# A change to a kernel

A Trainium2 kernel in raw Bass. Each change is traced through the code before it is run; then its result is given, and at the end why.

## The inputs

From the reference program:

~~~python
D_MODEL = 1024
BATCH = 1
SEQ = 512
DEPTH = 2
N_MIXERS = 2
N_A_LAYERS = (DEPTH + 1) // 2
N_B_LAYERS = DEPTH // 2
DIL_CONFIGS = ((128, 1), (512, 4), (2048, 16))
N_GROUPS = len(DIL_CONFIGS)
A_HEADS = 8
A_HEAD_DIM = 128
A_WIDTH = A_HEADS * A_HEAD_DIM
A_QKV_COLS = 3 * N_GROUPS * A_WIDTH
B_HEADS = 8
Q_LORA = 256
KV_LORA = 128
NOPE_DIM = 128
ROPE_DIM = 64
V_DIM = 128
QK_DIM = NOPE_DIM + ROPE_DIM
B_IN_COLS = Q_LORA + KV_LORA + ROPE_DIM
D_FF = 4 * D_MODEL
ROPE_THETA = 10000.0
EPS = 1e-6
Q_BLOCK = 128
NEG_FILL = -1e30
POOL_WINDOWS = (2, 4, 8, 16)
N_POOL_GROUPS = 4
POOL_GROUP_DIM = D_MODEL // 16
POOL_WIDTH = N_POOL_GROUPS * POOL_GROUP_DIM
HEAD_DIM = 64
N_Q_HEADS = D_MODEL // 128
N_KV_HEADS = 2
GROUP = N_Q_HEADS // N_KV_HEADS
Q_WIDTH = N_Q_HEADS * HEAD_DIM
KV_WIDTH = N_KV_HEADS * HEAD_DIM
WINDOW = 128
ROT_DIM = HEAD_DIM // 4
ROPE_THETA_2 = 500000.0
CONV_WIDTH = D_MODEL // 4
CONV_K = 3
N_BRANCHES = 3
FFN_K = 3
ALPHA = (2 * DEPTH) ** 0.25
def setup_inputs(seed=0):
    out = dict(first_inputs(seed))
    for name, value in second_inputs(seed + 1).items():
        if name != "x":
            out[name + "_2"] = value
    return out
def setup_inputs(seed=0):
    import zlib
    import numpy as np
    out = dict(_drawn_inputs(seed))
    spreads = {}
    factors = {'a_q_gain': 6.308,
     'a_k_gain': 5.762,
     'b_q_a_gain': 8.0,
     'b_kv_a_gain': 2.864,
     'b_q_gain': 8.0,
     'b_k_gain': 8.0,
     'pool_scale_2': 2.824,
     'attn_sinks_2': 59.568}
    for name, (base, spread) in spreads.items():
        noise = np.random.default_rng([zlib.crc32(name.encode()), seed]).standard_normal(out[name].shape)
        drawn = base * np.exp(spread * noise) if base else spread * noise
        out[name] = __import__('jax').numpy.asarray(drawn.astype(out[name].dtype))
    for name, factor in factors.items():
        out[name] = (out[name] * factor).astype(out[name].dtype)
    return out
~~~

## The kernel

This version passes the check below. Parts that the changes do not touch are left out, as marked.

~~~python
from contextlib import ExitStack, contextmanager
import numpy as np
import concourse.bass as bass
from concourse import mybir
F32 = mybir.dt.float32
F32R = mybir.dt.float32r
BF16 = mybir.dt.bfloat16
I32 = mybir.dt.int32
ALU = mybir.AluOpType
ACT = mybir.ActivationFunctionType
AX_X = mybir.AxisListType.X
P = 128
S = 512
D = 1024
KT = D // P
SLAB = 1024
SLOTS = 4
FIRST_LOW = 3
FREE = 4
NHF = 3
NSQ = 4
A_HEADS, A_GROUPS = 8, 3
B_HEADS = 8
D_FF = 4096
D_FF2 = ((8 * D // 3 + 127) // 128) * 128
UP_SETS = D_FF2 // P // 2
DEPTH2 = 2
ALPHA = float((2 * 2) ** 0.25)
A_SCALE = 128.0 ** -0.5
B_SCALE = 192.0 ** -0.5
H_SCALE = 64.0 ** -0.5
NEG = -1e30
TWO_PI = 6.283185307179586
ROUND = 12582912.0
C_IDENT, C_ONES, C_MEAN, C_ROT, C_HALF, C_SWAP = (P * n for n in range(6))
C_EPS6 = 6 * P
C_EPS5, C_FREQ, C_ISROT, C_NOTROT = (C_EPS6 + n for n in range(1, 5))
N_CONST = C_EPS6 + 6
P_MIX, P_FFN, P_AQK, P_BQA, P_BKVA = 0, 16, 32, 38, 40
P_BQN, P_BQR, P_BKN, P_BKR = 41, 42, 43, 44
P_BQK = 45
N_PAR = 46
L_POOL, L_CONV, L_LN1G, L_LN1B, L_LN2G, L_LN2B, L_SINK = 0, 2, 8, 16, 24, 32, 40
L_TAPS = 48
N_LPAR = L_TAPS + 3 * 4 * UP_SETS
L_MIX = N_LPAR
# ... lines 47 to 52 stand in the diff
    for pair in range(1, M_STEPS // M_PER):
        if j == m_round_at(pair) + lag:
            return pair
H_PARTS = ((0, 3), (3, 4), (7, 4))
H_STEPS = 16
HALVES = (slice(0, 256), slice(256, 512))
GATE_LEAD = 14
H_LAYER = dict(slab=120, group=38, split=4 + 8 + 8 + 2 * UP_SETS + 8, att=16, hl=1, sq=16, ln=2, ts=2, up=UP_SETS)
class Pos:
    def __init__(self, n, terms=()):
        self.n, self.terms = n, tuple(terms)
    def __add__(self, k):
        return Pos(self.n + k, self.terms)
    def inside(self, per, i):
        return Pos(self.n, self.terms + ((per, i),)) if per else self
    def times(self, k):
        return Pos(self.n * k, [(per * k, i) for per, i in self.terms])
    def value(self, k=0):
        v = self.n + k
        for per, i in self.terms:
            v = i * per + v
        return v
    def mod(self, m):
        assert all(per % m == 0 for per, _ in self.terms), (m, self.n)
        return self.n % m
    def div(self, m):
        assert all(per % m == 0 for per, _ in self.terms), (m, self.n)
        return Pos(self.n // m, [(per // m, i) for per, i in self.terms])
class Counts:
    NAMES = ("slab", "group", "split", "sq", "qk", "att", "ts", "hl", "ln", "up", "pre")
    def __init__(self):
        self.at = {name: Pos(0) for name in self.NAMES}
    def take(self, name, k=1):
        at = self.at[name]
        self.at[name] = at + k
        return at
    @contextmanager
    def stage(self, **adds):
        start = dict(self.at)
        yield
        for name in self.NAMES:
            went = self.at[name].n - start[name].n
            assert went in (0, adds.get(name, 0)), (name, went, adds)
            self.at[name] = start[name] + adds.get(name, 0)
    @contextmanager
    def loop(self, eng, runs, adds):
        start = dict(self.at)
        with eng.Fori(0, runs) as i:
            for name in self.NAMES:
                self.at[name] = start[name].inside(adds.get(name, 0), i)
            with self.stage(**adds):
                yield i
        for name in self.NAMES:
            self.at[name] = start[name] + runs * adds.get(name, 0)
def turns(c, runs, adds):
    for i in range(runs):
        with c.stage(**adds):
            yield i
def staggered(steps, lags, *pieces):
    for j in range(steps + max(lags)):
        for lag, piece in zip(lags, pieces):
            if 0 <= j - lag < steps:
                piece(j - lag)
def gate_tiles_at(i):
    return 2 if i < 2 else 1 if i < H_STEPS else 0
def add_waits(eng, sem, pos, k=0):
    if pos.terms or pos.n + k > 0:
        eng.wait_ge(sem, pos.value(k))
def block_program(nc, n_slabs, x_in, weights, consts, tables, masks_a, swaps_a, gains, table_h, layer_in, posn, out):
    with ExitStack() as ctx:
        def sb(name, shape, dt=F32):
            return ctx.enter_context(nc.sbuf_tensor(name, shape, dt))
        def sem(name):
            return ctx.enter_context(nc.semaphore(name))
        XT = sb("XT", [P, KT, S])
        HH = sb("HH", [P, KT, S], F32R)
        HL = sb("HL", [P, KT, S], F32R)
# ... lines 130 to 140 left out
        def tiles(at, n=1):
# ... lines 142 to 147 left out
        tab = tiles3(0, 4)
# ... lines 149 to 157 left out
        xg, t1, t2 = tiles(15), tiles(16), tiles(17)
# ... lines 159 to 161 left out
        relu = tiles3(18, 2)
        prob = tuple(tiles(18 + n) for n in range(6)) + tuple(
            arena[:, 42 * S + 256 + n * S:42 * S + 256 + (n + 1) * S] for n in range(2))
        pT = tiles3(16, 2)
        own = col[:, 0:32]
        st_both, st_other, st_least, st_gap, st_exp, st_weight = (
            xg[:, a:b] for a, b in ((0, 128), (128, 160), (160, 176), (176, 208), (208, 240), (240, 256)))
        qk = tiles3(24, 12)
        vA = tiles(36, 4).rearrange("p (t s) -> p t s", s=512)
        vB = arena[:, 40 * S:42 * S + 256].rearrange("p (t s) -> p t s", s=256)
        lat = tiles3(24, 4)
        msq = tiles3(28, 4)
        kR = tiles(32)
        m_in = tuple(tiles3(at, 5) for at in (33, 24))
        m_sq = tiles3(4, 5)
        kr_hi, kr_lo = HH[:, 3, :], HH[:, 4:6, :]
        qr2 = (HL[:, 3:5, :], HL[:, 5:7, :])
        vM2 = tuple(tiles(at, 2).rearrange("p (t s) -> p t s", s=256) for at in (40, 9))
        rs_k = (tiles3(13, 2), tiles3(23, 20)[:, 0:20:19, :])
        smM, pTM = tuple(tiles(18 + n) for n in range(3)), tiles3(21, 2)
        cosH, sinH = tiles(0), tiles(1)
        invc = tiles3(2, 2)
        mask_h = arena[:, 4 * S:4 * S + 256]
        posf = tiles(22)
        ang, red = tiles(23), tiles(24)
        UP = 16 + S
        u = arena[:, 5 * S:5 * S + 2 * UP].rearrange("p (n s) -> p n s", s=UP)
        wsum = arena[:, 8 * S:8 * S + 2 * UP].rearrange("p (n s) -> p n s", s=UP)
        pooled = tiles3(11, 2)
        mg = tiles3(5, 8)
        ycv = tiles3(5, 8)
        hfH = tiles3(13, NHF)
        xc, gb = tiles3(16, 2), tiles3(18, 2)
        sg = tiles3(16, 4)
        silu = tiles3(16, 2)
        gc, cy = tiles3(20, 2), tiles3(22, 2)
        sqH = tiles3(20, 4)
        CP = 2 + S
        cx = arena[:, 24 * S:24 * S + 2 * CP].rearrange("p (n s) -> p n s", s=CP)
        qh = tiles3(27, 5)
        kzH = tiles3(32, 2)
        vzH = tiles(34, 2).rearrange("p (h t s) -> p h t s", h=2, s=P)
        vtH = tiles(36)
        smH = tiles3(36, 3)
        out_raw = tiles(41)
        smH3 = tuple(tiles(36 + n) for n in range(3))
        pTH = tiles3(39, 2)
        rsH, dsq = tiles(37), tiles(38)
        sq8 = tuple(tiles(at) for at in (20, 21, 22, 23, 21, 13, 14, 15))
        t1H, t2H = tiles(40), tiles(41)
        ps = ctx.enter_context(nc.psum_tensor("ps", [P, 8, S], F32))
        psf = ps[:, :, :].rearrange("p b s -> p (b s)")
        x_load = [sem(f"x_load{n}") for n in range(4)]
        const_load, gain_load, out_done = sem("const_load"), sem("gain_load"), sem("out_done")
        q_first, warm_ready = sem("q_first"), sem("warm_ready")
        table_load, mask_load = sem("table_load"), sem("mask_load")
        table_h_load, layer_load = sem("table_h_load"), sem("layer_load")
        w_load = [sem(f"w_load{i}") for i in range(SLOTS)]
        w_hi, w_used = sem("w_hi"), sem("w_used")
        w_lo = [sem(f"w_lo{i}") for i in range(SLOTS)]
        w_first = sem("w_first")
        acc_free = [sem("acc_free0"), sem("acc_free1")]
        split_src, split_hi, split_done = sem("split_src"), sem("split_hi"), sem("split_done")
        sq_ready, sq_used = sem("sq_ready"), sem("sq_used")
        sq_low, qk_kept, ones_ready = sem("sq_low"), sem("qk_kept"), sem("ones_ready")
        ts_ready = sem("ts_ready")
        pre_ready = sem("pre_ready")
        rs_ready, qk_done = sem("rs_ready"), sem("qk_done")
        att_s, att_m, att_e, att_n = sem("att_s"), sem("att_m"), sem("att_e"), sem("att_n")
        ap_s, ap_m, ap_e, ap_x, ap_g, ap_w = (sem(f"ap_{n}") for n in "smexgw")
        ap_n, ap_t, ap_c, ap_v, ap_o, ap_h = (sem(f"ap_{n}") for n in "ntcvoh")
# ... lines 233 to 238 stand in the diff
        ang_ready, trig_ready = sem("ang_ready"), sem("trig_ready")
        pool_ready, mix_done, mix_taken = sem("pool_ready"), sem("mix_done"), sem("mix_taken")
        low_done = sem("low_done")
        kq_ready, rot_done, qh_done = sem("kq_ready"), sem("rot_done"), sem("qh_done")
        gate_ready = sem("gate_ready")
        vt_ready, vt_turned = sem("vt_ready"), sem("vt_turned")
        h_ready = sem("h_ready")
        ln_half, ln_mean, ln_x, ln_tile = sem("ln_half"), sem("ln_mean"), sem("ln_x"), sem("ln_tile")
        ln_rest, ln_off, ln_ms, ln_dsq = sem("ln_rest"), sem("ln_off"), sem("ln_ms"), sem("ln_dsq")
        ln_var, x_final = sem("ln_var"), sem("x_final")
        ln_last, ln_sum, sq_half = sem("ln_last"), sem("ln_sum"), sem("sq_half")
        off_ready, centred = sem("off_ready"), sem("centred")
        rs_half, src_half, hi_half = sem("rs_half"), sem("src_half"), sem("hi_half")
        dve_held, pe_held = sem("dve_held"), sem("pe_held")
        y_ready, silu_ready = sem("y_ready"), sem("silu_ready")
        block = ctx.enter_context(nc.Block())
        def held(eng, sem):
            eng.sem_inc(sem, 1)
        def bank(g, n):
            return ps[:, 4 * g.mod(2) + n, :]
        def flat(g, at, n):
            base = 4 * S * g.mod(2) + at
            return psf[:, base:base + n]
        def h_bank(g, at):
            return (4 * g.mod(2) + at) % 8
        def h_scores(g, j, h, w):
            return ps[:, h_bank(g, 4 + j % 2), h * w:(h + 1) * w]
        def h_turned(g, at, n):
            base = h_bank(g, 6) * S + at
            return psf[:, base:base + n]
        def h_out(g):
            base = h_bank(g, 7) * S
            return psf[:, base:base + P]
        def a_window(i):
            return (64, 192) if i == 0 else (0, 192) if i == 3 else (0, 256)
        def a_steps(hd):
            for unit in range(4):
                for half in range(2):
                    layout, i = 1 - unit // 2, 2 * (unit % 2) + half
                    first, width = a_window(i) if layout else (0, 256)
                    yield unit, half, layout, i, first, width
        def a_stat(layout, i, hd, kind):
            at = 16 * layout + 4 * i + 2 * hd + kind
            return own[:, at:at + 1]
        def a_out(g, hd):
            return bank(g, 2 + hd)
        def m_scores(j):
            return ps[:, (0, 4, 1)[j % 3], :]
        def q_scale(j):
            return col[:, 8 + j % 16:9 + j % 16]
        def q_scales(pair):
            at = 8 + M_PER * (pair % 2)
            return col[:, at:at + M_PER]
        def m_out(j):
            return ps[:, 3 + 4 * (j % 2), 0:P]
        def wait_set_free(eng, g):
            eng.wait_ge(acc_free[g.mod(2)], g.div(2).times(FREE).value(FREE))
        def wait_taken(eng, g, parts=FREE):
            eng.wait_ge(acc_free[g.mod(2)], g.div(2).times(FREE).value(FREE + parts))
        def wait_used(eng, slab):
            eng.wait_ge(w_used, slab.value(1 + SLOTS))
        @block.sync
        def _(sp):
            def x_piece(n):
                sp.dma_start(XT[:, 2 * n:2 * n + 2, :], x_in[:, 2 * n:2 * n + 2, :]).then_inc(x_load[n], 16)
            def first_slab(n):
                sp.dma_start(raw[:, n, :], weights[n]).then_inc(w_load[n], 16)
            x_piece(0)
            first_slab(0)
            x_piece(1)
            first_slab(1)
            first_slab(2)
            x_piece(2)
            x_piece(3)
            first_slab(3)
            sp.wait_ge(w_first, FIRST_LOW)
            with sp.Fori(1, n_slabs // SLOTS) as i:
                for n in range(SLOTS):
                    sp.wait_ge(w_hi, i * SLOTS + (n + 1 - SLOTS))
                    sp.dma_start(raw[:, n, :], weights[i * SLOTS + n]).then_inc(w_load[n], 16)
            for n in range(n_slabs - n_slabs % SLOTS, n_slabs):
                sp.wait_ge(w_hi, n + 1 - SLOTS)
                sp.dma_start(raw[:, n % SLOTS, :], weights[n]).then_inc(w_load[n % SLOTS], 16)
            pieces = ((0, 2), (2, 4), (4, 6), (6, 7), (7, 8))
            for a, b in pieces:
                sp.wait_ge(x_final, 2 * DEPTH2 * KT - KT + b)
                sp.dma_start(out[:, a:b, :], XT[:, a:b, :]).then_inc(out_done, 16)
# ... lines 326 to 331 stand in the diff
                    pool.dma_start(tab, tables).then_inc(table_load, 16)
                if slab == 2 * SLOTS:
                    pool.dma_start(mask_a, masks_a).then_inc(mask_load, 16)
# ... lines 335 to 340 stand in the diff
            act_f = nc.scalar.activation
            def log_and_exp():
                nc.scalar.preload_act_table_set("natural_log_exp_and_others")
            def high_part(s, w=SLAB):
                n = s.mod(SLOTS)
                act.wait_ge(w_load[n], s.div(SLOTS).times(16).value(16))
                act.wait_ge(w_used, s.value(1))
                act_f(wh[:, n, 0:w], raw[:, n, 0:w], ACT.Copy)
            def less_high_part(s, w=SLAB):
                n = s.mod(SLOTS)
                act_f(wl[:, n, 0:w], raw[:, n, 0:w], ACT.Identity, scale=-1.0).then_inc(w_hi, 1)
            def high_parts(first, k, widths=(SLAB,)):
                for j in range(k):
                    w = widths[j % len(widths)]
                    high_part(first + j, w)
                    less_high_part(first + j, w)
            def set_of(nslab, between=None, at=0, done=0):
                g, s = c.take("group"), c.take("slab", nslab)
                if done:
                    high_parts(s + (SLOTS + done), nslab - done)
                elif between is not None:
                    high_parts(s + SLOTS, at)
                    between()
                    high_parts(s + (SLOTS + at), nslab - at)
                else:
                    high_parts(s + SLOTS, nslab)
                return g, s + (nslab - 1)
            def write_high(dst, src, s):
                act.wait_ge(split_src, s.value(1))
                act_f(dst, src, ACT.Copy).then_inc(split_hi, 1)
            def first_norm(gain):
                n, s, second = c.take("sq", KT), c.take("split", KT), c.take("split", KT)
                g = c.take("group") + 2
                c.take("pre")
                c.take("ts")
                def raw_high(t):
                    act.wait_ge(x_load[t // 2], 16)
                    gained_high(gain, t)
                def square(t):
                    act_f(sq_first[:, t, :], XT[:, t, :], ACT.Square).then_inc(sq_ready, 1)
                def first_high(slab):
                    act.wait_ge(w_load[slab], 16)
                    act.wait_ge(w_used, slab + 1)
                    act_f(wh[:, slab, :], raw[:, slab, :], ACT.Copy).then_inc(w_hi, 1)
                act.wait_ge(gain_load, 16)
                raw_high(0)
                raw_high(1)
                first_high(0)
                raw_high(2)
                raw_high(3)
                first_high(1)
                first_high(2)
                raw_high(4)
                raw_high(5)
                square(0)
                square(1)
                high_parts(Pos(3), 1)
                raw_high(6)
                raw_high(7)
                square(2)
                square(3)
                high_parts(Pos(4), 1)
                for t in range(4, KT):
                    square(t)
                act.wait_ge(const_load, 16)
                act_f(ones_r[:, :], ones, ACT.Copy).then_inc(ones_ready, 1)
                act.wait_ge(sq_used, n.value(KT))
                act_f(rs_first, bank(g, 0), ACT.Ln, scale=1.0 / D, bias=cst[:, C_EPS6:C_EPS6 + 1])
                act.drain()
                act_f(rs_first, rs_first, ACT.Exp, scale=-0.5).then_inc(ts_ready, 1)
                high_parts(Pos(5), 1)
# ... lines 412 to 415 left out
            def a_first(second):
                g, s, n = c.take("group"), c.take("slab", 4), c.take("sq", 4)
# ... lines 418 to 484 left out
            def a_next(g, n, q):
                here, s = c.take("group"), c.take("slab", 4)
# ... lines 487 to 507 left out
            def a_finish(pair, g):
                here, s = c.take("group"), c.take("slab", 4)
# ... lines 510 to 522 left out
            def a_pair(pair, before, second):
# ... lines 524 to 538 left out
                g, s = c.take("group"), c.take("slab", 2)
# ... lines 540 to 582 left out
            g, s = c.take("group"), c.take("slab", 4)
# ... lines 584 to 599 left out
            m0, a = c.take("slab", 8), c.take("att", M_STEPS)
            high_parts(m0 + 3, 1, (512,))
            def m_next(k):
                high_parts(m0 + (SLOTS + k), 1, ((768, 512)[k % 2] if SLOTS + k < 8 else SLAB,))
# ... lines 604 to 606 left out
            def m_copies(b, n, first, pair):
                return act_f(m_in[pair % 2][:, first:first + n, :], ps[:, b:b + n, :], ACT.Copy)
            def m_gained(b, n, first, pair, gain):
                return act_f(m_in[pair % 2][:, first:first + n, :], ps[:, b:b + n, :], ACT.Identity,
# ... lines 611 to 630 left out
            m_gained(3, 1, 2, 0, P_BQR).then_inc(mp_gained, 1)
# ... lines 632 to 635 left out
            wait_used(act, m0)
# ... lines 637 to 639 left out
            wait_used(act, m0 + 1)
# ... lines 641 to 644 left out
            def m_round(j):
                pair = m_at(j, 1)
                if pair:
                    act.wait_ge(mp_proj, 3 * pair - 1)
                    m_gained(6, 1, 2, pair, P_BQR).then_inc(mp_gained, 1)
                    m_gained(5, 1, 0, pair, P_BQK)
                    m_squares(5, 2, 0, 2).then_inc(mp_free, 1)
                pair = m_at(j, 2)
# ... lines 653 to 657 left out
                pair = m_at(j, 3)
# ... lines 659 to 663 left out
                pair = m_at(j, 4)
                if pair:
                    m_query_scale(5, pair)
                pair = m_at(j, 5)
                if pair:
                    m_key_scale(5, pair)
                pair = m_at(j, 7)
                if pair:
                    wait_used(act, m0 + (2 * pair + 1))
# ... lines 673 to 701 left out
            def closing(nslab, beta, end=False):
                g, s, gl = c.take("group"), c.take("slab", nslab) + SLOTS, c.take("group")
# ... lines 704 to 775 left out
            for layer in turns(c, DEPTH2, H_LAYER):
# ... lines 777 to 801 left out
                gate, s = c.take("group"), c.take("slab", 4)
# ... lines 803 to 881 left out
        def _(pe):
# ... lines 883 to 892 left out
            def slab_set(nslab, per_slab, body, between=None, at=1, inside=None):
                g, s = c.take("group"), c.take("slab", nslab)
# ... lines 895 to 1024 left out
                    op.then_inc(ap_o, 1)
            def a_finish(g, pair, kt):
                if not 1 <= kt <= 5:
                    return
                for unit in (2 * kt - 2, 2 * kt - 1):
                    if unit >= 2:
                        a_output(g, pair, unit - 2)
                    if unit < 8:
                        a_turn(g, pair, unit)
            def a_pair(pair, ready, again, between, before):
                q = c.take("qk", 12)
                c.take("sq", 12)
                finish = (lambda kt: a_finish(before, pair - 1, kt)) if pair else None
                g0 = features(4, HH, HL, ready, inside=finish, between=between, at=2)
                g1 = features(4, HH, HL, again, inside=lambda kt: a_sums(g0, 3 * pair, kt))
                g2 = features(4, HH, HL, nothing, inside=lambda kt: a_sums(g1, 3 * pair + 1, kt))
                tokens(4, 2, 512, lambda x, kt, t: x[:, kt, t:S:4], inside=lambda kt: a_sums(g2, 3 * pair + 2, kt))
                gs = c.take("group")
                a_scores(gs, pair, 0, q)
                g = tokens(2, 4, 256, lambda x, kt, t: x[:, kt, t * P:(t + 1) * P], lambda: a_scores(gs, pair, 1, q))
                a_exchange(g, pair)
                return g
            def ffn():
                s1 = c.take("split", KT)
                for q in range(4):
                    s = c.take("split", 8)
                    features(4, HH, HL, nothing if q else split_ready(s1), between=None if q else norm_sum, at=2)
                    if q == 0:
                        scale_read()
                    features(4, HH, HL, nothing)
                    features(4, MH, ML, split_ready(s))
                    features(4, MH, ML, nothing)
            pe.sem_inc(w_used, SLOTS)
            g = c.take("group")
            pe.wait_ge(warm_ready, 1)
            for _ in range(6):
                mm(bank(g, 3), warm[:, 0:P], warm, start=True, stop=True)
            s1, s2 = c.take("split", KT), c.take("split", KT)
            c.take("sq", KT)
            c.take("ts")
            first_sum = c.take("pre").value(1)
            def first_norm():
                g = c.at["group"]
                wait_set_free(pe, g)
                pe.wait_ge(const_load, 16)
                pe.wait_ge(ones_ready, 1)
                pe.wait_ge(pre_ready, first_sum)
                mm(bank(g, 0), ones, sq_first[:, 0, :], start=True, stop=True).then_inc(sq_used, KT)
            before = None
            for pair in range(A_HEADS // 2):
                with c.stage(**A_PAIR):
                    if pair:
                        before = a_pair(pair, nothing, nothing, None, before)
                    else:
                        before = a_pair(pair, split_ready(s1), split_ready(s2), first_norm, before)
            def heads_ready(kt):
                if kt >= 6:
                    wait_taken(pe, before, 2 * (kt - 5))
            features(4, MH, ML, heads_ready, inside=lambda kt: a_finish(before, A_HEADS // 2 - 1, kt))
            features(4, MH, ML, nothing)
            ffn()
            s1 = c.take("split", KT)
            g = features(4, HH, HL, split_ready(s1), between=norm_sum, at=2)
            scale_read()
            keep_clock(c.at["group"], 3)
            pe.wait_ge(lat_sq, 1)
            mm(bank(g, 0), ones, msq[:, 0, :], start=True, stop=False)
            mm(bank(g, 0), ones, msq[:, 1, :], start=False, stop=True).then_inc(lat_sum, 1)
            pe.wait_ge(lat_sq, 2)
            mm(bank(g, 1), ones, msq[:, 2, :], start=True, stop=True).then_inc(lat_sum, 1)
            pe.wait_ge(lat_sq, 3)
# ... lines 1096 to 1101 stand in the diff
                slot = (m0 + 2 * pair).mod(SLOTS)
                for kt in range(2):
                    at = kt * 384 + t * P
                    if pair == 0:
                        split_ready(s1)(kt)
                    for w, x in ((wh, HH), (wh, HL), (wl, HH)):
                        op = mm(ps[:, b, :], w[:, slot, at:at + P], x[:, kt, :],
                                start=(kt == 0 and w is wh and x is HH), stop=(kt == 1 and w is wl))
                return op
            def m_k(pair, h, b):
                slot = (m0 + (2 * pair + 1)).mod(SLOTS)
                for w, x in ((wh, HH), (wh, HL), (wl, HH)):
                    op = mm(ps[:, b, :], w[:, slot, h * P:(h + 1) * P], x[:, 2, :],
                            start=(w is wh and x is HH), stop=(w is wl))
                return op
            def m_v(pair, b):
                slot = (m0 + (2 * pair + 1)).mod(SLOTS)
                for t in range(4):
                    for w, x in ((wh, HH), (wl, HH), (wh, HL)):
                        op = mm(ps[:, b + t // 2, (t % 2) * 256:(t % 2 + 1) * 256],
                                x[:, 2, t * P:(t + 1) * P], w[:, slot, 256:512],
                                start=(t % 2 == 0 and w is wh and x is HH),
                                stop=(t % 2 == 1 and x is HL), skip_group_check=True)
                return op
            def m_key_sums(n, b):
                pe.wait_ge(mp_added, n)
                for h in range(2):
                    op = mm(ps[:, b + h, :], ones, m_sq[:, 3 + h, :], start=True, stop=True)
                op.then_inc(mp_sum, 1)
            def m_query_sums(n, b):
                pe.wait_ge(mp_added, n)
                for k in range(M_PER):
                    h, r = k // 4, slice(k % 4 * P, (k % 4 + 1) * P)
                    op = mm(ps[:, b, 16 * k:16 * k + 16], m_sq[:, h, r], ones[:, 0:16], start=True, stop=True)
                op.then_inc(mp_sum, 1)
            wait_set_free(pe, c.at["group"])
            wait_set_free(pe, c.at["group"] + 1)
            m_weights(0)
            m_q(0, 2, 3).then_inc(mp_rope, 1)
            m_weights(1)
            split_ready(s1)(2)
            for h in range(2):
                op = m_k(0, h, 4 + h)
            op.then_inc(mp_proj, 1)
            for t in range(2):
                op = m_q(0, t, t)
            op.then_inc(w_used, 1)
            pe.wait_ge(mp_copied, 1)
            m_key_sums(1, 4)
            m_v(0, 6).then_inc(w_used, 1)
            def m_score(j):
                pair, h, r = j // M_PER, j // 4 % 2, slice((j % 4) * P, (j % 4 + 1) * P)
                if j == 0:
                    pe.wait_ge(mp_copied, 2)
                if j == 1:
                    m_query_sums(2, 2)
                    pe.wait_ge(mp_rs, 1)
                if j % 4 == 0:
                    pe.wait_ge(mp_done, 2 * pair + h + 1)
                x = m_in[pair % 2]
                mm(m_scores(j), x[:, h, r], x[:, 3 + h, :], start=True, stop=False)
                rope = qr2[pair % 2][:, h, r]
                mm(m_scores(j), rope, kr_hi, start=False, stop=False)
                mm(m_scores(j), rope, kr_lo[:, h, :], start=False, stop=True).then_inc(att_s, 1)
            def m_transpose(j):
                if j > 0:
                    pe.wait_ge(att_c, (a + j).value(0))
                pe.wait_ge(att_n, (a + j).value(1))
                for b in range(4):
                    op = nc.tensor.transpose(ps[:, 2, b * P:(b + 1) * P], smM[j % 3][:, b * P:(b + 1) * P], ident)
                op.then_inc(att_t, 1)
# ... lines 1173 to 1183 left out
            def m_project(j):
                pair = m_at(j, 0)
# ... lines 1186 to 1190 left out
                pair = m_at(j, 1)
# ... lines 1192 to 1196 left out
                pair = m_at(j, 2)
# ... lines 1198 to 1200 left out
                pair = m_at(j, 3)
# ... lines 1202 to 1204 left out
                pair = m_at(j, 4)
# ... lines 1206 to 1208 left out
                pair = m_at(j, 6)
# ... lines 1210 to 1218 left out
            def closing(nslab, xh, xl, end=False):
                g, s, gl = c.take("group"), c.take("slab", nslab), c.take("group")
# ... lines 1221 to 1287 left out
            for layer in turns(c, DEPTH2, H_LAYER):
# ... lines 1289 to 1307 left out
                gate, s = c.take("group"), c.take("slab", 4)
# ... lines 1309 to 1388 left out
        def _(dve):
# ... lines 1390 to 1409 left out
            def first_norm(gain):
# ... lines 1411 to 1414 left out
                def first_low(slab):
                    dve.wait_ge(w_hi, slab + 1)
                    v.tensor_tensor(wl[:, slab, :], raw[:, slab, :], wh[:, slab, :], ALU.subtract)\
# ... lines 1418 to 1480 left out
            def residual(nslab, half, scale=None):
                g, s = c.take("group"), c.take("slab", nslab)
# ... lines 1483 to 1496 left out
            def skip_set(nslab):
                s = c.take("slab", nslab)
# ... lines 1499 to 1506 left out
            def a_tile(hd_tile, n):
# ... lines 1508 to 1514 left out
                v.tensor_tensor(t1, xg, tab[:, 0, :], ALU.mult)
                v.tensor_tensor(t2[0:64, :], xg[64:P, :], tab[64:P, 1, :], ALU.mult)
                v.tensor_tensor(t2[64:P, :], xg[0:64, :], tab[0:64, 1, :], ALU.mult)
                dve.drain()
                if g3 == 0:
                    op = v.tensor_tensor(x, t1, t2, ALU.add)
                else:
                    by = lambda y: y.rearrange("p (l r) -> p r l", r=4)
                    op = v.tensor_tensor(x.rearrange("p (r l) -> p r l", r=4), by(t1), by(t2), ALU.add)
# ... lines 1524 to 1570 left out
            def a_pair(pair):
# ... lines 1572 to 1591 left out
                c.take("slab", 18)
# ... lines 1593 to 1615 left out
                                else:
                                    add_waits(dve, split_hi, s, 0)
                                v.scalar_tensor_tensor(out=relu[:, t % 2, :], in0=bank(g, t), scalar=0.0, in1=rsn,
                                                       op0=ALU.max, op1=ALU.mult)\
                                    .then_inc(acc_free[g.mod(2)], 1)
                            if t >= 1:
                                dve.wait_ge(split_hi, (s + t).value(0))
                                v.tensor_tensor(ML[:, 4 * half + t - 1, :], hf[:, (t - 1) % NHF, :],
                                                MH[:, 4 * half + t - 1, :], ALU.subtract).then_inc(split_done, 1)
                    residual(4, 0)
                    if q == 3:
                        after_first()
                    residual(4, 1)
                for q in range(4):
                    quarter(q)
            v.memset(warm, 1.0).then_inc(warm_ready, 1)
            dve.sem_inc(acc_free[0], 2 * FREE)
            dve.sem_inc(acc_free[1], FREE)
            dve.sem_inc(qk_done, 4)
            first_norm(P_MIX)
            a_zeros()
            dve.wait_ge(table_load, 16)
            for pair in range(A_HEADS // 2):
                with c.stage(**A_PAIR):
                    a_pair(pair)
            residual(4, 0)
            enter_first(P_FFN)
            residual(4, 1)
            enter_second(P_FFN)
            ffn(lambda: enter_first(P_MIX + 8))
            enter_second(P_MIX + 8)
            v.tensor_tensor(par[:, P_BQK:P_BQK + 1], par[:, P_BQN:P_BQN + 1], par[:, P_BKN:P_BKN + 1], ALU.mult)
            g, last = skip_set(4)
            scale_ready()
            wait_used(dve, last)
            for t in range(4):
                v.tensor_tensor(lat[:, t, :], bank(g, t), rsn, ALU.mult).then_inc(lat_taken, 1)
            gains3 = (P_BQA, P_BQA + 1, P_BKVA)
            kg, kt1, kt2 = tiles(18), tiles(19), tiles(20)
            def normed(t, tile):
                dve.wait_ge(lat_rs, 1 + t // 2)
                return v.scalar_tensor_tensor(out=tile, in0=lat[:, t, :], scalar=par[:, gains3[t]:gains3[t] + 1],
                                              in1=rs[:, t // 2, :], op0=ALU.mult, op1=ALU.mult)
            def swap32(dst, src, b):
                v.tensor_tensor(dst[b:b + 32, :], src[b + 32:b + 64, :], tab[b + 32:b + 64, 3, :], ALU.mult)
                v.tensor_tensor(dst[b + 32:b + 64, :], src[b:b + 32, :], tab[b:b + 32, 3, :], ALU.mult)
            dve.drain()
            v.tensor_scalar(kg, lat[:, 3, :], par[:, P_BKR:P_BKR + 1], None, ALU.mult)
            dve.drain()
            v.tensor_tensor(kt1, kg, tab[:, 2, :], ALU.mult)
            swap32(kt2, kg, 0)
            split(3, normed, hf, parts(HH, HL))
            swap32(kt2, kg, 64)
            dve.drain()
            v.tensor_tensor(kr_hi, kt1, kt2, ALU.add)
            v.tensor_tensor(kR, kt1, kt2, ALU.add)
            v.memset(kr_lo[64:P, 0, :].bitcast(F32), 0.0)
            v.memset(kr_lo[0:64, 1, :].bitcast(F32), 0.0)
            dve.drain()
            for h in range(2):
                r = slice(64 * h, 64 * h + 64)
                v.tensor_tensor(kr_lo[r, h, :], kR[r, :], kr_hi[r, :], ALU.subtract)
            def rope_start(pair):
                x = m_in[pair % 2][:, 2, :]
                dve.wait_ge(mp_gained, pair + 1)
                v.tensor_tensor(t1, x, tab[:, 2, :], ALU.mult)
                swap32(t2, x, 0)
            def rope_rest(pair):
                swap32(t2, m_in[pair % 2][:, 2, :], 64)
            def rope_whole():
                dve.drain()
# ... lines 1687 to 1693 stand in the diff
                v.tensor_tensor(qr2[pair % 2][other, h, :], xg[r, :], qr2[pair % 2][r, h, :], ALU.subtract)\
                    .then_inc(mp_done, 1)
            a = c.take("att", M_STEPS)
            c.take("slab", 8)
            def add_rope_squares(first, rope):
                for h in range(2):
                    rows = slice(64 * h, 64 * h + 64)
                    op = v.tensor_tensor(m_sq[rows, first + h, :], m_sq[rows, first + h, :], rope[rows, :], ALU.add)
                op.then_inc(mp_added, 1)
            rope_start(0)
            dve.wait_ge(mp_sq, 1)
            add_rope_squares(3, msq[:, 3, :])
            rope_rest(0)
            rope_whole()
            rope_high(0, 0)
            rope_low(0, 0)
            dve.wait_ge(mp_sq, 2)
            add_rope_squares(0, m_sq[:, 2, :])
            def m_prepare(j):
# ... lines 1713 to 1721 stand in the diff
                    add_rope_squares(0, m_sq[:, 2, :])
                pair = m_at(j, 3)
# ... lines 1724 to 1734 stand in the diff
                if pair:
                    rope_high(pair, 1)
                    rope_low(pair, 0)
                pair = m_at(j, 7)
                if pair:
                    rope_low(pair, 1)
            def m_top(j):
                pair, h = j // M_PER, j // 4 % 2
                dve.wait_ge(att_s, (a + j).value(1))
                held(dve, dve_held)
                if j % 4 == 0:
                    dve.wait_ge(mp_rs, 2 * pair + 2 if pair else 1)
                v.tensor_tensor_reduce(out=smM[j % 3], in0=m_scores(j), in1=rs_k[pair % 2][:, h, :], scale=B_SCALE, scalar=NEG,
                                       op0=ALU.mult, op1=ALU.max, accum_out=col[:, j % 2:j % 2 + 1])
                if j == 0:
                    dve.wait_ge(mp_rs, 2)
                dve.drain()
                v.tensor_scalar(col[:, 2 + j % 2:3 + j % 2], col[:, j % 2:j % 2 + 1], q_scale(j), -1.0, ALU.mult, ALU.mult)\
                    .then_inc(att_m, 1)
            m_bottom = normalise_row(S, smM)
            def m_normalise(j):
                dve.wait_ge(att_e, (a + j).value(1))
                m_bottom(j).then_inc(att_n, 1)
            def m_low(j):
                dve.wait_ge(att_h, (a + j).value(1))
                at = slice((j % 4) * P, (j % 4 + 1) * P)
                v.tensor_tensor(ML[:, j // 4, at], m_out(j), MH[:, j // 4, at], ALU.subtract).then_inc(mp_low, 1)
            staggered(M_STEPS, (0, 1, 4, 0), m_top, m_normalise, m_low, m_prepare)
            residual(4, 0)
            enter_first(P_FFN + 8)
            residual(4, 1)
            enter_second(P_FFN + 8)
            dve.wait_ge(table_h_load, 32)
            def reduced(dst, shift):
                v.tensor_scalar(t1H, dst, 1.0 / TWO_PI, 0.25 * shift, ALU.mult, ALU.add)
                dve.drain()
                v.tensor_scalar(t1H, t1H, ROUND, ROUND, ALU.add, ALU.subtract)
                dve.drain()
                for part in (6.28125, 0.0019350051879882812, 3.0199157663446332e-07):
                    v.scalar_tensor_tensor(out=dst, in0=t1H, scalar=-part, in1=dst, op0=ALU.mult, op1=ALU.add)
                    dve.drain()
                if shift:
                    v.tensor_scalar(dst, dst, TWO_PI / 4, None, ALU.add)
                    dve.drain()
                op = v.tensor_scalar(dst, dst, 3.1415925, -3.1415925, ALU.min, ALU.max)
                dve.drain()
                return op
            v.tensor_copy(t2H, posf.bitcast(I32))
            dve.drain()
            v.tensor_scalar(ang, t2H, cst[:, C_FREQ:C_FREQ + 1], None, ALU.mult)
            v.tensor_scalar(red, t2H, cst[:, C_FREQ:C_FREQ + 1], None, ALU.mult)
            dve.drain()
            reduced(ang, 0)
            reduced(red, 1)
            v.memset(kzH[64:P, 0, :], 0.0)
            v.memset(kzH[0:64, 1, :], 0.0)
            v.memset(vzH[:, 0, :, 64:P], 0.0)
            v.memset(vzH[:, 1, :, 0:64], 0.0).then_inc(ang_ready, 1)
            def copy_low(s, first):
                for t in range(4):
                    dve.wait_ge(split_hi, (s + t).value(first + 1))
                    v.tensor_tensor(HL[:, first + t, :], XT[:, first + t, :], HH[:, first + t, :], ALU.subtract)\
                        .then_inc(split_done, 1)
            stream = c.at["split"] + 32
            ffn(lambda: copy_low(stream, 0))
            c.take("split", KT)
            copy_low(stream, 4)
            dve.sem_inc(split_src, KT)
            dve.wait_ge(trig_ready, 1)
            v.tensor_scalar(cosH, cosH, cst[:, C_ISROT:C_ISROT + 1], cst[:, C_NOTROT:C_NOTROT + 1], ALU.mult, ALU.add)
            dve.drain().then_inc(h_ready, 1)
            def closing(nslab, scale, gamma, beta, end=False):
                g, s, gl = c.take("group"), c.take("slab", nslab), c.take("group")
# ... lines 1808 to 2086 left out
    for pair in range(A_HEADS // 2):
# ... lines 2088 to 2102 left out
    for pair in range(B_HEADS // 2):
# ... lines 2104 to 2208 left out
        for at, name in ((L_LN1G, "ln1_g_2"), (L_LN1B, "ln1_b_2"), (L_LN2G, "ln2_g_2"), (L_LN2B, "ln2_b_2")):
# ... lines 2210 to 2242 left out
~~~

## The check

Each version is built for the chip and then run in the instruction-level simulator with its race detector on. The run must end, and the outputs must be finite and agree with the reference within bounds. A version can fail by a data race, a semaphore race, a deadlock, NaN or inf, wrong values, a read of memory that it has not written, or a refusal by the build. The simulator fills memory that was never written with NaN and refuses most reads of bytes that still belong to an earlier tile.

## Change 1, to the kernel above

~~~diff
--- before.py
+++ after.py
@@ -47,6 +47,7 @@
 N_LALL = N_LPAR + 2 * P
 A_PAIR = dict(slab=18, group=6, sq=12, qk=12)
 M_STEPS, M_PER = 32, 8
+LATENT_SLAB = 4 * 18 + 8 + 4 * 16 + 4
 def m_round_at(pair):
     return max(M_PER * (pair - 1) - 1, 0)
 def m_at(j, lag):
@@ -233,6 +234,7 @@
         att_t, att_c, att_o, att_h = sem("att_t"), sem("att_c"), sem("att_o"), sem("att_h")
         lat_taken = sem("lat_taken")
         mp_gained, mp_copied, mp_rope = sem("mp_gained"), sem("mp_copied"), sem("mp_rope")
+        mp_rotated, mp_taken = sem("mp_rotated"), sem("mp_taken")
         lat_sq, lat_sum, lat_rs = sem("lat_sq"), sem("lat_sum"), sem("lat_rs")
         mp_proj, mp_sq, mp_added, mp_sum = sem("mp_proj"), sem("mp_sq"), sem("mp_added"), sem("mp_sum")
         mp_rs, mp_done, mp_v, mp_free, mp_low = sem("mp_rs"), sem("mp_done"), sem("mp_v"), sem("mp_free"), sem("mp_low")
@@ -326,6 +328,18 @@
             sp.wait_ge(out_done, 16 * len(pieces))
         @block.gpsimd
         def _(pool):
+            rope_slabs = tuple(LATENT_SLAB + k for k in (5, 7, 9))
+            def query_rope(pair):
+                x = m_in[pair % 2][:, 2, :]
+                pool.wait_ge(mp_gained, pair + 1)
+                pool.wait_ge(mp_taken, pair)
+                nc.gpsimd.tensor_tensor(t1, x, tab[:, 2, :], ALU.mult)
+                for b in (0, 64):
+                    pool.drain()
+                    nc.gpsimd.tensor_tensor(t2[b:b + 32, :], x[b + 32:b + 64, :], tab[b + 32:b + 64, 3, :], ALU.mult)
+                    pool.drain()
+                    nc.gpsimd.tensor_tensor(t2[b + 32:b + 64, :], x[b:b + 32, :], tab[b:b + 32, 3, :], ALU.mult)
+                pool.drain().then_inc(mp_rotated, 1)
             for slab in range(FIRST_LOW, n_slabs):
                 n = slab % SLOTS
                 if slab == SLOTS:
@@ -335,6 +349,8 @@
                     pool.dma_start(swap_a, swaps_a).then_inc(mask_load, 16)
                 pool.wait_ge(w_hi, slab + 1)
                 pool.dma_start(wl[:, n, :], weights[slab], accum_op=ALU.add).then_inc(w_lo[n], 16)
+                if slab in rope_slabs:
+                    query_rope(rope_slabs.index(slab) + 1)
         @block.scalar
         def _(act):
             c = Counts()
@@ -1096,6 +1112,7 @@
             keep_clock(g, 3)
             s1 = c.take("split", 3)
             m0, a = c.take("slab", 8), c.take("att", M_STEPS)
+            assert m0.n == LATENT_SLAB
             def m_weights(k):
                 wait_low(m0 + k)
             def m_q(pair, t, b):
@@ -1687,7 +1704,9 @@
                 v.tensor_tensor(xg, t1, t2, ALU.add)
             def rope_high(pair, h):
                 r = slice(64 * h, 64 * h + 64)
-                v.tensor_tensor(qr2[pair % 2][r, h, :], t1[r, :], t2[r, :], ALU.add)
+                op = v.tensor_tensor(qr2[pair % 2][r, h, :], t1[r, :], t2[r, :], ALU.add)
+                if h:
+                    op.then_inc(mp_taken, 1)
             def rope_low(pair, h):
                 r, other = slice(64 * h, 64 * h + 64), slice(64 - 64 * h, P - 64 * h)
                 dve.drain()
@@ -1713,9 +1732,6 @@
                 if j == 0:
                     rope_high(0, 1)
                     rope_low(0, 1)
-                pair = m_at(j, 1)
-                if pair:
-                    rope_start(pair)
                 pair = m_at(j, 2)
                 if pair:
                     dve.wait_ge(mp_free, 5 * pair - 3)
@@ -1724,11 +1740,9 @@
                 if pair:
                     dve.wait_ge(mp_free, 5 * pair - 2)
                     add_rope_squares(3, msq[:, 3, :])
-                pair = m_at(j, 4)
-                if pair:
-                    rope_rest(pair)
                 pair = m_at(j, 5)
                 if pair:
+                    dve.wait_ge(mp_rotated, pair)
                     rope_whole()
                     rope_high(pair, 0)
                 pair = m_at(j, 6)
~~~

### Trace

1. The hunks in order.
 - `LATENT_SLAB = 4 * 18 + 8 + 4 * 16 + 4` = 148.
 - Two new semaphores, `mp_rotated` and `mp_taken`.
 - On the GpSimd queue, `query_rope(pair)` reads `m_in[pair % 2][:, 2, :]` and `tab`, writes `t1` (tile 16) and `t2` (tile 17), and increments `mp_rotated`. It runs after the low-part DMAs of slabs 153, 155 and 157.
 - On PE, `assert m0.n == LATENT_SLAB`.
 - On VectorE, `rope_high(pair, 1)` increments `mp_taken`. `rope_start` (lag 1) and `rope_rest` (lag 4) are removed for pairs 1 to 3, and a wait on `mp_rotated` is added at lag 5.

2. Does the assertion hold? On PE, `a_pair` takes 4+4+4+4+2 = 18 slabs, four times: 72. Two `features(4, MH, ML, ...)` calls give 80. `ffn` has 4 quarters of 4 sets of 4: 64, so 144. The latent set of 4 gives 148. `m0.n` is 148, so the assertion is met. Pair p uses slabs 148+2p and 149+2p. The rope slabs are m0+5, m0+7 and m0+9, mapped to pairs 1, 2 and 3.

3. New operands. `tensor_tensor` on GpSimd reads SBUF only: `m_in`, `t1`, `t2` and `tab` are arena tiles, never PSUM. For `t2[b:b + 32]`, both inputs start at partition b+32 and the output starts at b, as in `swap32`. Starts are 0, 32, 64, 96 with 32 partitions each. The Trainium skill's GPSIMD page says each core works on its native 16 partitions; it does not state whether the output may start in another quadrant than the inputs. The two inputs always start alike. This stays a residual doubt about the build, not a finding.

4. Is the arithmetic the same? `rope_start` and `rope_rest` made `t1 = x * tab[:, 2, :]` and `swap32` at b = 0 and 64: `dst[b:b+32] = src[b+32:b+64] * tab[b+32:b+64, 3]` and its mirror. The Pool loop over `b in (0, 64)` writes the same four blocks, so all 128 partitions of `t2` are filled. Values agree.

5. Order inside Pool. The Trainium skill's GPSIMD page warns that consecutive Pool instructions are no barrier between cores. Here no Pool instruction reads what a previous one wrote: `t1` is not read on Pool, and the four `t2` blocks are disjoint. The increment sits on the last `pool.drain()`, and the PSUM page says a drain waits for the engine to go fully idle. So `mp_rotated` = p means both tiles are complete for pair p.

6. RAW on `m_in`. ACT does `m_gained(3, 1, 2, 0, P_BQR).then_inc(mp_gained, 1)` for pair 0 and `m_gained(6, 1, 2, pair, P_BQR).then_inc(mp_gained, 1)` for later ones. The count after pair p is p+1, and Pool waits for `pair + 1`: 2, 3, 4. One engine increments, in order, so no other increment can satisfy a wait early.

7. RAW on `tab`. Pool issues `pool.dma_start(tab, tables).then_inc(table_load, 16)` but never waits on `table_load` itself. Is its read ordered after the landing? VectorE executes `dve.wait_ge(table_load, 16)` before the pairs, and Pool waits on `mp_taken >= 1`, which VectorE increments afterwards. The chain closes it.

8. WAR on `t1` and `t2`. VectorE readers for pair p are `rope_whole` (`xg = t1 + t2`), `rope_high(p, 0)` and `rope_high(p, 1)`. `rope_low` reads `xg` and `qr2` only. Pair 0: whole, high 0, then `rope_low(0, 0)` with `dve.drain()`, then `rope_high(0, 1)` at j = 0 makes `mp_taken` 1. Pair 1: `m_round_at(1)` = 0, so whole and high 0 come at j = 5; `m_top(6)` with its `dve.drain()` follows; high 1 comes at j = 6, making 2. Pair 2 starts from 7: j = 12 and 13, making 3. Pair 3 starts from 15: j = 20 and 21. Pool waits for 1, 2, 3, so each overwrite follows the last reader of the previous pair.

9. The return direction. `dve.wait_ge(mp_rotated, pair)` stands before `rope_whole()` at lag 5, and high 0 and high 1 follow on the same queue. Values 1, 2, 3 match three increments. The removed VectorE wait on `mp_gained` guarded only the `x` read that moved; VectorE now inherits it through Pool.

10. WAR on `m_in[1][:, 2]`. Pair 1 is read by Pool; pair 3 overwrites it at ACT j = 16, behind `mp_proj >= 8`. Pool's read leads to `mp_rotated` 1, then VectorE's `mp_done` 3, which PE needs at `m_score(8)`. The placing of pair 3's projection on PE at lag 0 (j = 15) puts it well after; the body itself is left out. Slot 0 changes hands from pair 0 to pair 2 with VectorE as pair 0's reader, unchanged.

11. Other users of tiles 16 and 17 in this phase: `smM` is 18 to 20, `pTM` 21 and 22, `rs_k` 13, 14, 23 and 42, `m_sq` 4 to 8, `m_in` 24 to 28 and 33 to 37, `vM2` 9, 10, 40 and 41. None meets 16 or 17. `tab` is 0 to 3. The place of `hf` is left out, but its use precedes `mp_taken` 1 on VectorE.

12. Can Pool block its own weight stream into a cycle? Query 1 comes after slab m0+5's DMA and needs `mp_gained` 2, hence PE's pair 1 rope projection on slab m0+2, already issued. Slab m0+5's high part needs slab m0+1 free, released by `m_v(0, 6).then_inc(w_used, 1)` before the score loop. Held back meanwhile is m0+6, first needed by pair 3 around j = 15, while query 1 needs only VectorE j = 0.

13. Query 2 follows m0+7. ACT frees the way at lag 7 of pair 1, j = 7, with `wait_used(act, m0 + (2 * pair + 1))`; it needs `mp_gained` 3 (ACT j = 8) and `mp_taken` 2 (VectorE j = 6). VectorE waits for it only at j = 12. Pair 2's slabs m0+4 and m0+5 were issued earlier. Query 3 follows m0+9, whose high part comes with pair 2 at about j = 14; it needs ACT j = 16 and VectorE j = 13, against VectorE's wait at j = 20. Pair 3's m0+6 and m0+7 are already issued before query 2. No cycle appears; the exact spots of `m_next` within the rounds are left out.

14. Weighing. No ordering gap is found. The riskiest new access is Pool's overwrite of `t1` and `t2`, closed by `pool.wait_ge(mp_taken, pair)` against the increment on `rope_high(pair, 1)`. Next is Pool blocking its DMA queue, which closes by the j counts. The remaining doubt is the partition shift on GpSimd and the unseen `m_next` lines. The forecast is that it will pass.

Verdict before the run: it passes the check (chance of passing: 84 in 100).

### Result

The version passed the check. It also gave the right result on a Trainium2 chip.

## Why change 1 passed

A near version failed with a data race:

~~~text
RaceCondition: Serialization hazard (Pool instruction with Q7 core 2 reading SBUF partitions 32-47 then Pool instruction with Q7 core 0 reading SBUF partitions 32-47): the earlier instruction is Pool instruction #160 and engine Pool is only synchronized with Pool instructions through #4 when the current instruction issues; two Q7 cores both reading, or both writing, the same 16 SBUF partitions at the same time can corrupt data and hang the Pool engine (seen on trn2 hardware). Make the Pool engine wait for the earlier instruction's completion before it issues the current one.
Earlier instruction:
[cut]
~~~

From that version to this one:

~~~diff
--- before.py
+++ after.py
@@ -336,6 +336,8 @@
                 nc.gpsimd.tensor_tensor(t1, x, tab[:, 2, :], ALU.mult)
                 for b in (0, 64):
+                    pool.drain()
                     nc.gpsimd.tensor_tensor(t2[b:b + 32, :], x[b + 32:b + 64, :], tab[b + 32:b + 64, 3, :], ALU.mult)
-                    op = nc.gpsimd.tensor_tensor(t2[b + 32:b + 64, :], x[b:b + 32, :], tab[b:b + 32, 3, :], ALU.mult)
+                    pool.drain()
+                    nc.gpsimd.tensor_tensor(t2[b + 32:b + 64, :], x[b:b + 32, :], tab[b:b + 32, 3, :], ALU.mult)
                 pool.drain().then_inc(mp_rotated, 1)
             for slab in range(FIRST_LOW, n_slabs):
~~~

The likeliest break is on the Pool queue itself, inside `query_rope`. The `t1` multiply covers all 128 partitions from start 0, so Q7 core 2 reads partitions 32-47. The first `t2` multiply at b = 0 reads `x[b + 32:b + 64, :]` from start 32; cores are counted from the operand's start partition, so there core 0 reads 32-47. Two cores then touch the same 16 partitions, and without a drain or a wait nothing holds the second instruction back.

The near version lacked the two in-loop `pool.drain()` lines. Its message names exactly this core pattern: core 2 and then core 0, both reading 32-47. It is cut before the operands, but the `t2` multiplies span 32 partitions and use only cores 0 and 1, so a core 2 on 32-47 belongs to the `t1` multiply (#160), and only the first `t2` multiply at b = 0 starts its reads at 32.

Here a `pool.drain()` stands between every two consecutive multiplies, and the closing `pool.drain().then_inc(mp_rotated, 1)` separates one query from the next. The PSUM page says a drain waits for the engine to go fully idle.

The deciding rule, that two reads or two writes by different cores conflict, comes from the message; the GPSIMD page warns only of reading what another core wrote. Cross-engine order holds through `mp_gained`, `mp_taken` and `mp_rotated`.

The trace in hindsight. Steps 6 to 9 close the cross-engine risks with correct values: `mp_gained` 2, 3, 4; `mp_taken` 1, 2, 3; `mp_rotated` 1, 2, 3.

Step 5 came nearest to the real risk but tested only a read after a write. It never asked whether two cores read the same partitions, and it credited only the closing drain, so the in-loop drains that decide the case go unnamed. The final step ranked the overwrite of `t1` and `t2` as riskiest instead.

The run and the chip settle step 3's doubt about the partition shift: it was accepted and gave the right result. Steps 10 to 13 lean in part on left-out lines (the projection body, the place of `hf`, `m_next`); the pass shows no deadlock there.

To carry over. When work moves to GpSimd as consecutive instructions whose operands start at different partitions, map each operand's Q7 cores from its start partition, and check that a drain or completion wait separates any two instructions in which different cores read, or write, the same 16 partitions, even if no data flows between them.
